# A change to a kernel

A Trainium2 kernel in raw Bass. Each change is traced through the code before it is run; then its result is given, and at the end why.

## The inputs

From the reference program:

~~~python
D_MODEL = 1024
BATCH = 1
SEQ = 512
DEPTH = 2
GRID_W = 64
CTX_LEN = 256
N_MIXERS = 3
DN_ALPHA = (2 * DEPTH) ** 0.25
DN_BETA = (8 * DEPTH) ** -0.25
LN_EPS = 1e-5
RK_HEAD = 64
RK_HEADS = D_MODEL // RK_HEAD
RK_DECAY_LORA = 64
RK_ICLR_LORA = 64
RK_GATE_LORA = 128
RK_DECAY_SCALE = math.exp(-0.5)
RK_GN_EPS = 64e-5
POOL_WINDOWS = (2, 4, 8, 16)
POOL_GROUP = D_MODEL // len(POOL_WINDOWS)
GDN_HEAD = 128
GDN_HEADS = D_MODEL // GDN_HEAD
GDN_CONV = 4
GDN_CHUNK = 64
GDN_NORM_EPS = 1e-6
GDN_IN = 4 * D_MODEL + 4 * GDN_HEADS
D_FF = 2816
N_EXPERTS = 8
TOP_K = 2
D_FF_EXPERT = 1408
N_RWKV_LAYERS = len(range(0, DEPTH, N_MIXERS))
N_POOL_LAYERS = len(range(1, DEPTH, N_MIXERS))
N_GDN_LAYERS = len(range(2, DEPTH, N_MIXERS))
N_DENSE_LAYERS = len(range(0, DEPTH, 2))
N_MOE_LAYERS = len(range(1, DEPTH, 2))
DEPTH_2 = 1
HEAD_DIM = 64
MIX_WIDTH = D_MODEL
WIDTH_A = MIX_WIDTH // 2
WIDTH_B = MIX_WIDTH - WIDTH_A
N_HEADS_A = WIDTH_A // HEAD_DIM
CONV_WIDTH = 3
def setup_inputs(seed=0):
    out = dict(first_inputs(seed))
    for name, value in second_inputs(seed + 1).items():
        if name != "x":
            out[name + "_2"] = value
    return out
def setup_inputs(seed=0):
    import zlib
    import numpy as np
    out = dict(_drawn_inputs(seed))
    spreads = {}
    factors = {'ctx': 5.675,
     'c_ctx': 5.844,
     'rk_w1': 3.408,
     'rk_w2': 3.507,
     'rk_k_k': 6.218,
     'rk_lnx_g': 3.09,
     'rk_lnx_b': 8.0,
     'moe_router_b': 5.662,
     'norm1_g_2': 3.198,
     'q_norm_a_2': 8.0,
     'k_norm_a_2': 8.0,
     'q_norm_b_2': 8.0,
     'k_norm_b_2': 8.0,
     'lambda_q1_2': 3.799,
     'lambda_k1_2': 3.555,
     'lambda_q2_2': 4.277,
     'lambda_k2_2': 3.64,
     'conv_b_2': 5.056}
    for name, (base, spread) in spreads.items():
        noise = np.random.default_rng([zlib.crc32(name.encode()), seed]).standard_normal(out[name].shape)
        drawn = base * np.exp(spread * noise) if base else spread * noise
        out[name] = jnp.asarray(drawn.astype(out[name].dtype))
    for name, factor in factors.items():
        out[name] = (out[name] * factor).astype(out[name].dtype)
    return out
~~~

## The kernel

This version passes the check below. Parts that the changes do not touch are left out, as marked.

~~~python
from contextlib import ExitStack
import numpy as np
from concourse import mybir
from concourse.bass import AP, IndirectOffsetOnAxis, ds
F32 = mybir.dt.float32
I32 = mybir.dt.int32
F32R = mybir.dt.float32r
ALU = mybir.AluOpType
ACT = mybir.ActivationFunctionType
AX = mybir.AxisListType.X
P = 128
D = 1024
KT = D // P
SEQ = 512
# ... lines 15 to 20 left out
NE = 8
FE = 1408
ET = FE // P
TT = SEQ // P
# ... lines 25 to 37 left out
SLOTS = 3
SLOT = FT * P
# ... lines 40 to 58 left out
class Marks:
    def __init__(self, sem, names, first=0):
        self.sem, self.names, self.next, self.first = sem, list(names), 0, first
        assert len(set(self.names)) == len(self.names)
    def at(self, name, it=0):
        return it * len(self.names) + self.names.index(name) + (1 + self.first)
    def trips(self, it):
        return it * len(self.names) + self.first
    def begin(self, eng):
        eng.sem_inc(self.sem, self.first)
    def did(self, name):
        assert self.names[self.next % len(self.names)] == name, (name, self.names[self.next % len(self.names)])
        self.next += 1
        return self.sem, 1
class Ring:
    def __init__(self, nc, ctx):
        self.all = ctx.enter_context(nc.sbuf_tensor("w_ring", [P, SLOTS * SLOT], F32))
        self.buf = [self.all[:, s * SLOT:(s + 1) * SLOT] for s in range(SLOTS)]
        self.loaded = [ctx.enter_context(nc.semaphore(f"w_loaded{s}")) for s in range(SLOTS)]
        self.used = [ctx.enter_context(nc.semaphore(f"w_used{s}")) for s in range(SLOTS)]
        self.drained = [ctx.enter_context(nc.semaphore(f"ps_drained{s}")) for s in range(SLOTS)]
        self.rounded = [ctx.enter_context(nc.semaphore(f"w_rounded{s}")) for s in range(SLOTS)]
        self.split = [ctx.enter_context(nc.semaphore(f"w_split{s}")) for s in range(SLOTS)]
        self.splits = [0] * SLOTS
        self.fills = [0] * SLOTS
        self.drains = [0] * SLOTS
# ... lines 85 to 94 left out
    def __init__(self, nc, ctx, ring, name, width):
        self.nc, self.ring, self.width = nc, ring, width
        hi, lo = (ctx.enter_context(nc.sbuf_tensor(f"sb_{q}_{name}", [P, SLOTS, width], F32R)) for q in ("hi", "lo"))
        self.hi, self.lo = ([t[:, s, :] for s in range(SLOTS)] for t in (hi, lo))
    def leading(self, act, s, trip):
        act.wait_ge(self.ring.loaded[s], (self.ring.fills[s] + trip + 1) * 16)
        self.nc.scalar.activation(self.hi[s], self.ring.buf[s][:, 0:self.width], ACT.Copy).then_inc(
            self.ring.rounded[s], 1)
    def rest(self, dve, s, trip):
        dve.wait_ge(self.ring.rounded[s], self.ring.splits[s] + trip + 1)
        w = self.ring.buf[s][:, 0:self.width]
        self.nc.vector.tensor_tensor(self.lo[s], w, self.hi[s].bitcast(F32), ALU.subtract).then_inc(self.ring.split[s], 1)
# ... lines 107 to 131 left out
    def __init__(self, kernel, ctx, name, up=FT):
        self.nc, self.ring, self.name, self.UP = kernel.nc, kernel.ring, name, up
        self.hi, self.lo = ([ctx.enter_context(self.nc.sbuf_tensor(f"sb_{q}_{name}{i}", [P, 2 * KT * P], F32R)) for i in range(2)]
                            for q in ("hi", "lo"))
        self.w_hi, self.w_lo, self.half, self.x_hi, self.x_lo = (
            kernel.sem(f"{name}_{q}") for q in ("weights_leading", "weights_rest", "half_used", "hidden_leading", "hidden_rest"))
# ... lines 138 to 143 left out
    def leading(self, act, item):
        n, at, width = self.where(item)
        before = item - 2
        if 0 <= before:
            if before >= self.UP and (before - self.UP) % 2 == 0:
                act.wait_ge(self.half, (before - self.UP) // 2 + 1)
            else:
                self.chunk_used(act, self.where(before)[0])
        act.wait_ge(self.ring.loaded[n % SLOTS], (self.ring.fills[n % SLOTS] + n // SLOTS + 1) * 16)
        self.nc.scalar.activation(self.hi[item % 2][:, 0:width], self.ring.buf[n % SLOTS][:, at:at + width], ACT.Copy).then_inc(
            self.w_hi, 1)
    def rest(self, dve, item):
        n, at, width = self.where(item)
        dve.wait_ge(self.w_hi, item + 1)
        self.nc.vector.tensor_tensor(self.lo[item % 2][:, 0:width], self.ring.buf[n % SLOTS][:, at:at + width],
                                     self.hi[item % 2][:, 0:width].bitcast(F32), ALU.subtract).then_inc(self.w_lo, 1)
    def up(self, pe, ps, n, hi, lo, entered=None):
# ... lines 161 to 197 left out
class Entry:
    def __init__(self, kernel, ctx, name, src, own, gamma, beta, layer, scale, shift, SQ, R, H, HH=None, HL=None):
        self.k, self.nc, self.src, self.own, self.SQ, self.R, self.H, self.HH, self.HL = kernel, kernel.nc, src, own, SQ, R, H, HH, HL
        self.gamma, self.beta, self.center = gamma, beta, beta is not None
        self.by, self.plus = (kernel.mod[:, layer, at:at + KT, 0] for at in (scale, shift))
        self.cols = kernel.sb(ctx, name + "_cols", 2, KT)
        self.squares = range(KT if self.center else 5)
        center = self.center
        self.pe_m = kernel.marks(name + "_pe", ["mean"] * center + ["var"])
        self.pool_m = kernel.marks(name + "_pool", ["s45"] * center)
        self.act_m = kernel.marks(name + "_act", [f"q{k}" for k in self.squares] + ["root"] + [f"h{k}" for k in range(1, KT, 2)] * (HH is not None)
                                  + [f"x{k}" for k in range(KT)] * (center and HH is not None))
        self.dve_m = kernel.marks(name + "_dve", (["s01", "s23", "s03"] + [f"c{k}" for k in range(KT)] if center else
                                                  ["q7", "q6", "s67", "q5", "s57"]) + ["by"] + ["scaled"] * center + ["plus", "rec"]
                                  + [x for k in range(KT + 2) for x in [f"n{k}"] * (k < KT) + [f"h{k - 2}"] * (k >= 2 and k % 2 == 0)]
                                   * (HH is not None))
    def pool(self):
        if self.center:
            self.nc.gpsimd.tensor_tensor(self.SQ[:, 2, :], self.src[:, 4, :], self.src[:, 5, :], ALU.add).then_inc(
                *self.pool_m.did("s45"))
    def tensor(self, pe, idle=None):
        ps, src, SQ, mean = self.k.ps, self.src, self.SQ, self.k.con("mean")
# ... lines 220 to 222 left out
                    pe.wait_ge(self.pool_m.sem, self.pool_m.at("s45"))
                if x == 3:
                    pe.wait_ge(self.dve_m.sem, self.dve_m.at("s03"))
# ... lines 226 to 231 left out
            pe.wait_ge(self.dve_m.sem, self.dve_m.at("s57"))
# ... lines 233 to 236 left out
        S, dve_m, act_m = self.nc.scalar, self.dve_m, self.act_m
# ... lines 238 to 242 left out
        act.wait_ge(self.pe_m.sem, self.pe_m.at("var"))
# ... lines 244 to 246 left out
    def scalar(self, act, weights):
        S, dve_m, act_m = self.nc.scalar, self.dve_m, self.act_m
        self.scalar_sums(act, weights)
        for k in range(KT):
            act.wait_ge(dve_m.sem, dve_m.at(f"n{k}"))
            S.activation(self.HH[:, k, :], self.own[:, k, :], ACT.Identity, bias=self.cols[:, 1, k:k + 1],
                         scale=self.cols[:, 0, k:k + 1]).then_inc(self.k.s_hi, 1)
            if k % 2:
                S.activation(self.H[:, k, :], self.own[:, k, :], ACT.Identity, bias=self.cols[:, 1, k:k + 1],
                             scale=self.cols[:, 0, k:k + 1]).then_inc(*act_m.did(f"h{k}"))
        if self.center:
            for k in range(KT):
                S.activation(self.k.X[:, k, :], self.own[:, k, :], ACT.Identity, bias=self.beta[:, k:k + 1],
                             scale=self.gamma[:, k:k + 1]).then_inc(*act_m.did(f"x{k}"))
    def vector_sums(self, dve, weights):
        V, SQ, R, src, own, dve_m, act_m, ps = (self.nc.vector, self.SQ, self.R, self.src, self.own, self.dve_m, self.act_m, self.k.ps)
# ... lines 263 to 265 left out
            dve.wait_ge(dve_m.sem, dve_m.at("s23"))
            V.tensor_tensor(SQ[:, 0, :], SQ[:, 0, :], SQ[:, 1, :], ALU.add).then_inc(*dve_m.did("s03"))
            dve.wait_ge(self.pe_m.sem, self.pe_m.at("mean"))
# ... lines 269 to 284 left out
        dve.wait_ge(act_m.sem, act_m.at("root"))
        V.reciprocal(R[:, :], R[:, :]).then_inc(*dve_m.did("rec"))
        dve.wait_ge(dve_m.sem, dve_m.at("rec"))
    def vector(self, dve, weights):
        V, R, src, own, dve_m, act_m = self.nc.vector, self.R, self.src, self.own, self.dve_m, self.act_m
        self.vector_sums(dve, weights)
        def whole(k):
            if k % 2:
                dve.wait_ge(act_m.sem, act_m.at(f"h{k}"))
            else:
                dve.wait_ge(self.k.s_hi, self.k.parted + k + 1)
# ... lines 296 to 298 left out
            V.tensor_tensor(self.HL[:, k, :], self.H[:, k, :], self.HH[:, k, :].bitcast(F32), ALU.subtract).then_inc(self.k.s_lo, 1)
        for k in range(KT + 2):
            if k < KT:
# ... lines 302 to 307 stand in the diff
def over_chunks(eng, n, body):
    trips = n // SLOTS
# ... lines 310 to 321 left out
def project(pe, ring, ps, n, m_tiles, k_tiles, moving, width=BANK, between=None):
# ... lines 323 to 332 left out
class Kernel:
    def __init__(self, nc, A):
        self.nc, self.A = nc, A
        self.ctx = ExitStack()
        self.held = []
    def sb(self, ctx, name, *shape):
        return ctx.enter_context(self.nc.sbuf_tensor("sb_" + name, [P, *shape], F32))
    def right(self, ctx, name):
        return ctx.enter_context(self.nc.sbuf_tensor("sb_" + name, [P, KT, SEQ], F32, side="right"))
    def before(self, name, *shape):
        with self.nc.sbuf_tensor(f"sb_{name}", [P, *shape], F32) as early:
            pass
        return early
    def shared(self, ctx, name, *shape):
        with self.nc.sbuf_tensor(f"sb_{name}", [P, *shape], F32) as whole:
            pass
        return whole, ctx.enter_context(self.nc.sbuf_tensor(f"sb_{name}_rest", [P, *shape], F32R))
    def marks(self, name, names, first=0):
        return Marks(self.sem(name), names, first)
    def sem(self, name):
        sem = self.nc.alloc_semaphore(name=name)
        self.held.append(sem)
        return sem
# ... lines 356 to 359 left out
    def col(self, name, i=0, n=1):
        a = COLS[name][0] + i
        return self.par[:, a:a + n]
    def con(self, name, i=0, n=P):
        a = CONST[name][0] + i
        return self.cst[:, a:a + n] if a < KEPT else self.masks[:, a - KEPT:a - KEPT + n]
    def keep_warm(self, pe, bank, products):
        for _ in range(products):
            pe.matmul(self.ps[:, bank, :], self.con("ones"), self.cst[:, 0:BANK], start=True, stop=True)
# ... lines 369 to 375 left out
            self.mod = self.sb(ctx, "mod", 3, 48, 2)
            self.tiny = self.sb(ctx, "tiny", 8)
            self.cs = self.sb(ctx, "c_silu", 3, KT, 2)
            self.ps = ctx.enter_context(nc.psum_tensor("ps", [P, 8, BANK], F32))
# ... lines 380 to 413 left out
        nc, A, ring, ps, mod = self.nc, self.A, self.ring, self.ps, self.mod
        S, V, G = nc.scalar, nc.vector, nc.gpsimd
        NR, NADA = KT // 2, 8
        R = SEQ // GRID_W
# ... lines 418 to 422 left out
        dve_m = self.marks("mix_dve", [f"{q}{k}" for q in ("xw", "xa", "xk", "xv") for k in range(KT)] + ["xr"])
        pe_m = self.marks("mix_pe", [f"{q}{k}" for q in ("w", "a") for k in range(KT)] + ["g"])
        act_m = self.marks("mix_act", ["w", "a", "g"])
        pool_m = self.marks("mix_pool", ["xg"])
# ... lines 427 to 653 left out
        nc, A, ring, ps = self.nc, self.A, self.ring, self.ps
        V, S, G = nc.vector, nc.scalar, nc.gpsimd
# ... lines 656 to 868 left out
                            pool.wait_ge(f_pe.sem, f_pe.at("norm", p))
# ... lines 870 to 951 left out
                            pe.wait_ge(o_act.sem, o_act.at("root", p - 2))
# ... lines 953 to 961 left out
                                    pe.wait_ge(f_act.sem, f_act.at("root", p + 2))
# ... lines 963 to 997 left out
                        def at(d):
                            return slice(chunk_at(n, d), chunk_at(n, d) + CH)
# ... lines 1000 to 1006 left out
                                pe.wait_ge(f_pool.sem, f_pool.at("R", p))
# ... lines 1008 to 1161 left out
                            act.wait_ge(o_pe.sem, o_pe.at("var", p))
# ... lines 1163 to 1221 left out
                                    dve.wait_ge(f_pool.sem, f_pool.at("R", p - 1))
# ... lines 1223 to 1227 left out
                            dve.wait_ge(f_act.sem, f_act.at("root", p))
# ... lines 1229 to 1239 left out
                            dve.wait_ge(o_pe.sem, o_pe.at("mean", p))
                            return V.tensor_tensor(YS[:, 1, :], YS[:, 0, :], ps[:, 6, :], ALU.subtract)
                        lo, hi = OUT_CUTS[int(x[3])]
                        dve.wait_ge(o_act.sem, o_act.at("root", p))
# ... lines 1244 to 1295 left out
    def residual(self, name, src, n, m_tiles, k_tiles, moving, layer, gate, alpha, load_x=None, parts=False):
        with ExitStack() as st:
            split = None
            if parts:
                split = Split(self.nc, st, self.ring, name, m_tiles * k_tiles * P)
                split.whole = [moving(k) for k in range(k_tiles)]
                split.x_hi, split.x_lo = (st.enter_context(self.nc.sbuf_tensor(f"sb_{name}_{q}", [P, k_tiles, SEQ], F32R))
# ... lines 1303 to 1309 left out
    def residual_block(self, name, src, n, m_tiles, k_tiles, moving, layer, gate, alpha, load_x, split):
        nc, ring, ps, X = self.nc, self.ring, self.ps, self.X
        T = X if alpha is None else self.T
        V = nc.vector
# ... lines 1314 to 1316 left out
        with nc.Block() as block:
            @block.sync
            def _(sp):
                if load_x is not None:
                    sp.dma_start(X[:, :, :], load_x).then_inc(s_x, 16)
                if split:
                    for c in range(SLOTS, n):
                        sp.wait_ge(ring.used[c % SLOTS], ring.used_at(c % SLOTS, c // SLOTS - 1))
                        sp.dma_start(ring.buf[c % SLOTS][:, 0:width], src[c]).then_inc(ring.loaded[c % SLOTS], 16)
                else:
                    load_chunks(sp, ring, src, n, width)
            @block.tensor
            def _(pe):
                if split:
                    self.keep_warm(pe, 5, 4)
                    split.project(pe, ps, n, m_tiles, k_tiles, lambda k: split.x_hi[:, k, :], lambda k: split.x_lo[:, k, :],
                                  (self.s_lo, self.parted))
                else:
                    project(pe, ring, ps, n, m_tiles, k_tiles, moving)
                if name == "wout":
                    self.keep_warm(pe, 6, 2)
# ... lines 1338 to 1354 left out
            def _(dve):
                if split:
                    for k in range(k_tiles):
                        dve.wait_ge(self.s_hi, self.parted + k + 1)
                        V.tensor_tensor(split.x_lo[:, k, :], split.whole[k], split.x_hi[:, k, :].bitcast(F32),
                                        ALU.subtract).then_inc(self.s_lo, 1)
# ... lines 1361 to 1364 left out
                def body(s, trip, c):
# ... lines 1366 to 1368 left out
                    for m in range(m_tiles):
                        t = T[:, ds(c * m_tiles + m, 1), :].rearrange("p a n -> p (a n)")
                        g = self.mod[:, layer, ds(c * m_tiles + (gate + m), 1), 0:1].rearrange("p a b -> p (a b)")
                        last = V.scalar_tensor_tensor(out=t, in0=ps[:, 2 * s + m, :], scalar=g, in1=t,
# ... lines 1373 to 1462 stand in the diff
        nc, A, ring, ps, H, X, mod = self.nc, self.A, self.ring, self.ps, self.H, self.X, self.mod
        S, V = nc.scalar, nc.vector
# ... lines 1465 to 1471 left out
        with ExitStack() as st:
            HID, REST = self.shared(st, "hid", FT, SEQ)
            G, ACC = self.sb(st, "silu", SLOTS, SEQ), self.sb(st, "ada_acc", 2, BANK)
            AW = [H[:, 4 * i:4 * i + 4, :].rearrange("p k n -> p (k n)") for i in range(2)]
# ... lines 1476 to 1480 left out
            def ada_scale(dve, j):
                if j >= 2:
                    dve.wait_ge(s_asum, j - 1)
                for kt in range(KT):
                    if kt % 4 == 0:
                        dve.wait_ge(s_aw[kt // 4], 16 * (j + 1))
                    w, scale = AW[kt // 4][:, kt % 4 * BANK:kt % 4 * BANK + BANK], self.cs[:, 1 + j // 12, kt, 0:1]
# ... lines 1488 to 1501 left out
            def ada_add(dve, j):
                layer, at = 1 + j // 12, 4 * (j % 12)
# ... lines 1504 to 1507 left out
            FEAT = st.enter_context(nc.sbuf_tensor("sb_ffn_features", [P, 2 * KT, SEQ], F32R))
            HH, HL = FEAT[:, 0:KT, :], FEAT[:, KT:2 * KT, :]
# ... lines 1510 to 1535 left out
                def _(pool):
                    enter.pool()
                    with pool.Fori(0, ITEMS + 2) as i:
                        pool.dma_start(self.A["x_rows"][ds(i * P, P), :], self.A["zeros"][:, 0:D]).then_inc(s_zero, 16)
                    with pool.Fori(NE, ITEMS) as i:
                        pool.dma_start(self.A["y_rows"][ds(i * P, P), :], self.A["zeros"][:, 0:D]).then_inc(s_zero, 16)
                    pool.wait_ge(s_zero, 16 * (ITEMS + 2 + ITEMS - NE))
# ... lines 1543 to 1611 left out
        self.T = self.right(self.t, "t_again")
    def pool(self):
        nc, ring, ps, X, T = self.nc, self.ring, self.ps, self.X, self.T
        V, S = nc.vector, nc.scalar
        R, WIDE = SEQ // GRID_W, GRID_W + 2 * PADW
# ... lines 1617 to 1620 left out
        dve_m = self.marks("pool_dve", [f"n{k}" for k in order] + [x for g in groups for x in
                                                                  [f"s{g}.{i}" for i in range(g + 1)] + [f"mean{g}", f"pooled{g}"]] + ["gps"])
        act_m = self.marks("pool_act", [f"h{k}" for k in order] + [f"x{k}" for k in order])
        Q = self.B0
        with ExitStack() as st:
# ... lines 1626 to 1633 left out
            with nc.Block() as block:
                @block.sync
                def _(sp):
                    sp.dma_start(ring.buf[0][:, 0:2048], self.A["w_pool"]).then_inc(s_w, 16)
                @block.gpsimd
                def _(pool):
                    enter.pool()
                    for at in (0, PADW + GRID_W):
                        nc.gpsimd.memset(pad[:, :, :, at:at + PADW], 0.0).then_inc(s_zero, 1)
# ... lines 1643 to 1669 left out
                def _(dve):
# ... lines 1671 to 1676 left out
                    for g in groups:
# ... lines 1678 to 1694 left out
                        last.then_inc(*dve_m.did(f"mean{g}"))
# ... lines 1696 to 1700 left out
                    V.tensor_tensor(gps[:, :], self.col("pscale", 0, 8), self.mod[:, 1, 16:24, 0], ALU.mult).then_inc(
                        *dve_m.did("gps"))
                    mine("gps")
                    dve.wait_ge(s_a, KT)
                    for x, m in enumerate(order):
# ... lines 1706 to 1712 stand in the diff
            self.items = st.enter_context(self.nc.sbuf_tensor("sb_items", [P, ITEMS + 2], I32))
            self.gates = self.sb(st, "gates", TT, 2)
            self.experts()
            self.collect()
        self.norm("ln11", self.T, self.col("lng", 24, 8), self.col("lnb", 24, 8), 1, 8, 0)
    def token_rows(self, buf, t):
        return buf[:, 2 * t:2 * t + 2, :].rearrange("p a n -> p (a n)")
    def experts(self):
        nc, A, ring, ps, H = self.nc, self.A, self.ring, self.ps, self.H
# ... lines 1722 to 1733 stand in the diff
        assert ROUND % SLOTS == 0 and KT * 2 * HCOL == SLOT and ET * YCOL == SLOT
        HTB = (3, 4, 3)
# ... lines 1736 to 1744 left out
        pe_m = trip_marks("moe_pe", [f"up{c}" for c in range(5)] + ["t0", "up5", "up6", "t1", "up7", "t2", "x0", "x1"]
                          + [f"down{j}" for j in range(DOWN)])
        act_m = trip_marks("moe_act", [f"silu{c}" for c in range(5)] + ["t0", "silu5", "silu6", "t1", "silu7", "t2", "x0", "x1"]
                           + [f"y{j}" for j in range(DOWN)])
        dve_m = trip_marks("moe_dve", [f"hid{c}" for c in range(5)] + ["t0", "hid5", "hid6", "t1", "hid7", "t2", "x0", "x1"])
        pool_m = trip_marks("moe_pool", ["y_written"])
        s_picked, s_first_hi, s_first_t = self.sem("moe_first_turned"), self.sem("moe_first_rounded"), self.sem("moe_first_copied")
        mark_of = [f"up{c}" if c < UP else f"down{c - UP}" for c in range(ROUND)]
        with ExitStack() as st:
            def parted(name, *shape):
                return (st.enter_context(nc.sbuf_tensor(f"sb_{name}_{q}", [P, *shape], F32R)) for q in ("hi", "lo"))
# ... lines 1756 to 1762 stand in the diff
            cmp, eq = (YO[:, i * spare:(i + 1) * spare].rearrange("p (t a b) -> p t a b", t=TT, a=NE) for i in range(2))
            pick = YO[:, 2 * spare:2 * spare + TT * P].rearrange("p (t n) -> p t n", t=TT)
            rank, E, Z, mx, first, second, sel, row, tmp, tmp2, tmp3, tmp4, jump = (
                self.sb(st, n, TT, NE) for n in ("rank", "rexp", "rz", "rmx", "sel1", "sel2", "sel", "rrow", "rtmp", "rtmp2",
                                                 "rtmp3", "rtmp4", "rjump"))
            rowf = self.sb(st, "rowf", TT, 2)
            rw, rb, low = self.sb(st, "rw", KT * NE), self.sb(st, "rb", NE), G[:, 1, 0:NE * NE]
# ... lines 1770 to 1775 stand in the diff
            def slot_at(c, i):
                return c % SLOTS, i * TURN + c // SLOTS
            def raw_at(c, i):
                return c % RAW, i * (ROUND // RAW) + c // RAW
            with nc.Block() as block:
# ... lines 1781 to 1822 left out
                def _(pe):
# ... lines 1824 to 1828 left out
                    def turn_hidden(b, i):
                        pe.wait_ge(dve_m.sem, dve_m.at(f"hid{min(UP - 1, ((4 * b + 4) * P - 1) // HCOL)}", i))
                        for k in range(4 * b, min(4 * b + 4, ET)):
                            last = pe.transpose(ps[:, HTB[b], (k % 4) * P:(k % 4 + 1) * P], HR[:, k * P:(k + 1) * P],
                                                self.con("id"))
                        last.then_inc(*pe_m.did(f"t{b}"))
                    def three(out, x_hi, x_lo, w_hi, w_lo, first, end):
# ... lines 1836 to 1848 stand in the diff
                            n = 2 * t + g
                            if n >= 4:
                                pe.wait_ge(s_ht, n - 3)
                            for k in range(4):
# ... lines 1853 to 1858 stand in the diff
                            last = pe.matmul(ps[:, 7, t * NE:(t + 1) * NE], before[:, :] if u == t else self.con("ones"),
                                             sel[:, u, :], start=(u == 0), stop=(u == t))
                    for u in range(TT):
                        last = pe.matmul(ps[:, 7, TT * NE:(TT + 1) * NE], self.con("ones"), sel[:, u, :],
# ... lines 1863 to 1866 left out
                    pe.wait_ge(route.sem, route.at("pick"))
# ... lines 1868 to 1874 left out
                    pe.wait_ge(route.sem, route.at("items"))
# ... lines 1876 to 1914 left out
                def _(act):
                    def leading(c, i):
                        s, at = slot_at(c, i)
                        r, n = raw_at(c, i)
                        act.wait_ge(loaded[r], (n + 1) * 16)
                        S.activation(WH[:, s, :], raw[r], ACT.Copy).then_inc(rounded[s], 1)
# ... lines 1921 to 1927 stand in the diff
                    act.wait_ge(route.sem, route.at("shift"))
                    S.activation(E[:, :, :], Z[:, :, :], ACT.Exp).then_inc(s_exp, 1)
# ... lines 1930 to 1936 stand in the diff
                                     ACT.Copy).then_inc(s_first_hi, 1)
                    act.wait_ge(route.sem, route.at("items"))
                    n = count(act)
# ... lines 1940 to 1965 left out
                def _(dve):
# ... lines 1967 to 1969 left out
                    def rest(c, i, between=None):
                        s, at = slot_at(c, i)
                        dve.wait_ge(rounded[s], at + 1)
                        if between is not None:
                            rest_of(c, i, slice(0, SLOT // 2))
                            between()
                        rest_of(c, i, slice(SLOT // 2 if between is not None else 0, SLOT)).then_inc(parts[s], 1)
                    def x_rest(half):
                        b = ps[:, XB[half], :].rearrange("p (k n) -> p k n", n=P)
                        return V.tensor_tensor(XL[:, 4 * half:4 * half + 4, :], b, XH[:, 4 * half:4 * half + 4, :].bitcast(F32),
                                               ALU.subtract)
                    def mine(name):
# ... lines 1982 to 1991 stand in the diff
                    other = L[:, :, :].unsqueeze(2).broadcast_to(full)
                    own = L[:, :, :].unsqueeze(3).broadcast_to(full)
                    V.tensor_tensor(cmp[:, :, :, :], other, own, ALU.is_gt).then_inc(*did("gt"))
                    V.tensor_tensor(eq[:, :, :, :], other, own, ALU.is_equal).then_inc(*did("eq"))
                    mine("eq")
                    tie = low[:, :].rearrange("p (a b) -> p a b", b=NE).unsqueeze(1).broadcast_to(full)
                    V.tensor_tensor(eq[:, :, :, :], eq[:, :, :, :], tie, ALU.mult).then_inc(*did("eqlow"))
                    mine("eqlow")
                    V.tensor_tensor(cmp[:, :, :, :], cmp[:, :, :, :], eq[:, :, :, :], ALU.add).then_inc(*did("beats"))
                    mine("beats")
                    V.tensor_reduce(rank[:, :, :], cmp[:, :, :, :], AX, ALU.add).then_inc(*did("rank"))
                    mine("rank")
                    V.tensor_scalar(first[:, :, :], rank[:, :, :], 0.5, None, ALU.is_lt).then_inc(*did("first"))
                    V.tensor_scalar(sel[:, :, :], rank[:, :, :], 1.5, None, ALU.is_lt).then_inc(*did("sel"))
                    mine("sel")
                    V.tensor_tensor(second[:, :, :], sel[:, :, :], first[:, :, :], ALU.subtract).then_inc(*did("second"))
# ... lines 2008 to 2083 left out
                    with dve.Fori(0, n) as i:
# ... lines 2085 to 2102 left out
                        for c in range(UP + 1, ROUND):
                            rest((c + 2) % ROUND, i + (c + 2) // ROUND)
                @block.gpsimd
                def _(pool):
                    for m in (pe_m, act_m, dve_m, pool_m):
# ... lines 2108 to 2113 stand in the diff
                        for c in range(2):
                            nc.gpsimd.indirect_dma_start(
                                A["x_rows"], IndirectOffsetOnAxis(ap=self.row_at[:, t, c:c + 1], axis=0),
# ... lines 2117 to 2120 left out
                    with pool.Fori(0, n) as i:
# ... lines 2122 to 2127 left out
                        pool.sem_inc(*pool_m.did("y_written"))
    def collect(self):
        nc, A, ps, T, X = self.nc, self.A, self.ps, self.T, self.X
# ... lines 2131 to 2137 left out
            def _(pool):
                for t in range(TT):
                    for c, buf in enumerate((YA, YB)):
                        nc.gpsimd.indirect_dma_start(
                            self.token_rows(buf, t), None, A["y_rows"],
                            IndirectOffsetOnAxis(ap=self.row_at[:, t, c:c + 1], axis=0)).then_inc(s_in[t], 16)
            @block.scalar
            def _(act):
                S.activation(T[:, :, :], X[:, :, :], ACT.Copy, scale=ALPHA).then_inc(s_t, 1)
# ... lines 2147 to 2405 left out
                def _(sp):
                    for t in range(TT):
                        if t >= 2:
                            sp.wait_ge(dve_m.sem, dve_m.at(f"b{last_of(t - 2, 0)}.1"))
                        if t:
                            self.first_bias(sp, GT2[t % 2], s_g[t % 2], t, GW)
                    sp.wait_ge(pe_m.sem, pe_m.at(f"s{U - 1}"))
                    sp.wait_ge(dve_m.sem, dve_m.at(f"b{U - 1}.1"))
                    self.first_weights(sp, self.A["w_out"], 2 * KT * P)
# ... lines 2415 to 2619 left out
                def _(pe):
                    enter.tensor(pe)
                    for c in range(FT):
                        flow.up(pe, ps, c, lambda k: HH[:, k, :], lambda k: HL[:, k, :], (self.s_lo, self.parted))
                    for c in range(KT):
                        flow.down(pe, ps, c, hidden_hi, hidden_lo)
                @block.gpsimd
                def _(pool):
                    for q in (*cv, *hid):
                        pool.sem_inc(q, 1)
                    nc.gpsimd.memset(UP[:, :, :, :], 0.0).then_inc(s_z, 1)
# ... lines 2631 to 2823 left out
~~~

## The check

Each version is built for the chip and then run in the instruction-level simulator with its race detector on. The run must end, and the outputs must be finite and agree with the reference within bounds. A version can fail by a data race, a semaphore race, a deadlock, NaN or inf, wrong values, a read of memory that it has not written, or a refusal by the build. The simulator fills memory that was never written with NaN and refuses most reads of bytes that still belong to an earlier tile. The race detector takes semaphore waits and drains, with what follows from them, as order. Queue order serves between TensorE's matmuls and transposes, except in the row-tile case below; on another engine it does not order a compute instruction's write after an earlier compute instruction's read, whatever the distance. It also counts as data races, when nothing orders them, two engines on one PSUM bank and 32-partition quadrant, reads included; two matmuls from different row tiles of one tiling mode into one bank and quadrant; and two Pool instructions in which different Q7 cores both read or both write the same 16 partitions, the cores being counted from each operand's start partition. A wait on an engine's compute instruction covers its earlier compute instructions. Most reads of SBUF or PSUM bytes last written under another tensor's name are refused, padding included.

## Change 1, to the kernel above

~~~diff
--- before.py
+++ after.py
@@ -302,6 +302,65 @@
                 V.tensor_tensor(own[:, k, :], src[:, k, :], R[:, :], ALU.mult).then_inc(*dve_m.did(f"n{k}"))
             if k >= 2:
                 whole(k - 2)
+class Norm:
+    def __init__(self, kernel, src, gamma, beta, layer, scale, shift, SQ, R):
+        self.k, self.nc, self.src, self.gamma, self.beta, self.SQ, self.R = kernel, kernel.nc, src, gamma, beta, SQ, R
+        self.layer, self.scale, self.shift = layer, scale, shift
+        tiles = range(KT)
+        self.pe_m, self.act_m, self.dve_m, self.pool_m = (Marks(sem, names, at) for sem, names, at in zip(kernel.norm_sems, (
+            ["mean", "var"], [f"q{k}" for k in tiles] + ["root"] + [f"x{k}" for k in tiles],
+            ["s01", "s23", "s03"] + [f"c{k}" for k in tiles] + ["rec"] + [f"n{k}" for k in tiles] + [f"h{k}" for k in tiles],
+            ["s45"]), kernel.normed))
+        kernel.normed = [at + len(m.names) for at, m in zip(kernel.normed, (self.pe_m, self.act_m, self.dve_m, self.pool_m))]
+    def pool(self):
+        self.nc.gpsimd.tensor_tensor(self.SQ[:, 2, :], self.src[:, 4, :], self.src[:, 5, :], ALU.add).then_inc(
+            *self.pool_m.did("s45"))
+    def tensor(self, pe, idle):
+        ps, src, SQ, mean = self.k.ps, self.src, self.SQ, self.k.con("mean")
+        for x, part in enumerate((src[:, 6, :], src[:, 7, :], SQ[:, 2, :], SQ[:, 0, :])):
+            if x == 2:
+                pe.wait_ge(self.pool_m.sem, self.pool_m.at("s45"))
+            if x == 3:
+                pe.wait_ge(self.dve_m.sem, self.dve_m.at("s03"))
+            last = pe.matmul(ps[:, 6, :], mean, part, start=(x == 0), stop=(x == 3))
+        last.then_inc(*self.pe_m.did("mean"))
+        for k in range(KT):
+            pe.wait_ge(self.act_m.sem, self.act_m.at(f"q{k}"))
+            last = pe.matmul(ps[:, 7, :], mean, SQ[:, k, :], start=(k == 0), stop=(k == KT - 1))
+        last.then_inc(*self.pe_m.did("var"))
+        self.k.keep_warm(pe, 5, idle)
+    def scalar(self, act, weights):
+        S, src, dve_m, act_m = self.nc.scalar, self.src, self.dve_m, self.act_m
+        for k in range(KT):
+            act.wait_ge(dve_m.sem, dve_m.at(f"c{k}"))
+            S.activation(self.SQ[:, k, :], src[:, k, :], ACT.Square).then_inc(*act_m.did(f"q{k}"))
+        weights()
+        act.wait_ge(self.pe_m.sem, self.pe_m.at("var"))
+        S.activation(self.R[:, :], self.k.ps[:, 7, :], ACT.Sqrt, bias=self.k.tiny[:, 0:1]).then_inc(*act_m.did("root"))
+        for k in range(KT):
+            act.wait_ge(dve_m.sem, dve_m.at(f"n{k}"))
+            S.activation(self.k.X[:, k, :], src[:, k, :], ACT.Identity, bias=self.beta[:, k:k + 1],
+                         scale=self.gamma[:, k:k + 1]).then_inc(*act_m.did(f"x{k}"))
+    def vector(self, dve, weights):
+        V, src, SQ, R, ps, dve_m, act_m = self.nc.vector, self.src, self.SQ, self.R, self.k.ps, self.dve_m, self.act_m
+        for a, b in ((0, 1), (2, 3)):
+            V.tensor_tensor(SQ[:, a // 2, :], src[:, a, :], src[:, b, :], ALU.add).then_inc(*dve_m.did(f"s{a}{b}"))
+        dve.wait_ge(dve_m.sem, dve_m.at("s23"))
+        V.tensor_tensor(SQ[:, 0, :], SQ[:, 0, :], SQ[:, 1, :], ALU.add).then_inc(*dve_m.did("s03"))
+        dve.wait_ge(self.pe_m.sem, self.pe_m.at("mean"))
+        for k in range(KT):
+            V.tensor_tensor(src[:, k, :], src[:, k, :], ps[:, 6, :], ALU.subtract).then_inc(*dve_m.did(f"c{k}"))
+        weights()
+        dve.wait_ge(act_m.sem, act_m.at("root"))
+        V.reciprocal(R[:, :], R[:, :]).then_inc(*dve_m.did("rec"))
+        dve.wait_ge(dve_m.sem, dve_m.at("rec"))
+        for k in range(KT):
+            V.tensor_tensor(src[:, k, :], src[:, k, :], R[:, :], ALU.mult).then_inc(*dve_m.did(f"n{k}"))
+        mod = self.k.mod
+        for k in range(KT):
+            dve.wait_ge(act_m.sem, act_m.at(f"x{k}"))
+            V.tensor_scalar(self.k.H[:, k, :], self.k.X[:, k, :], mod[:, self.layer, self.scale + k, 0:1],
+                            mod[:, self.layer, self.shift + k, 0:1], ALU.mult, ALU.add).then_inc(*dve_m.did(f"h{k}"))
 def with_next(n, s, trip, c, f):
     if not isinstance(c, int) or c + 1 < n:
         f((s + 1) % SLOTS, trip + (s == SLOTS - 1))
@@ -1373,90 +1432,23 @@
                                                       op0=ALU.mult, op1=ALU.add)
                     last.then_inc(ring.drained[s], 1)
                 over_chunks(dve, n, body)
-    def norm(self, name, src, gamma, beta, layer, scale, shift, center=True):
-        nc, ps, X, H, mod = self.nc, self.ps, self.X, self.H, self.mod
-        V, S = nc.vector, nc.scalar
-        tiles = range(KT)
-        squares = tiles if center else range(5)
-        pe_m, act_m, dve_m, pool_m = (Marks(sem, names, at) for sem, names, at in zip(self.norm_sems, (
-            ["mean"] * center + ["var"], [f"q{k}" for k in squares] + ["root"] + [f"x{k}" for k in tiles] * center,
-            ["s01", "s23", "s03"] * center + [f"c{k}" for k in tiles] * center
-            + ["gs", "q7", "q6", "s67", "q5", "s57"] * (not center) + ["rec"] + [f"n{k}" for k in tiles] + [f"h{k}" for k in tiles],
-            ["s45"] * center), self.normed))
-        self.normed = [at + len(m.names) for at, m in zip(self.normed, (pe_m, act_m, dve_m, pool_m))]
+    def norm(self, name, src, gamma, beta, layer, scale, shift):
         with ExitStack() as st:
             SQ, R = self.sb(st, name + "sq", KT, SEQ), self.sb(st, name + "r", SEQ)
-            gs = self.sb(st, name + "gs", KT)
-            with nc.Block() as block:
-                if center:
-                    @block.gpsimd
-                    def _(pool):
-                        nc.gpsimd.tensor_tensor(SQ[:, 2, :], src[:, 4, :], src[:, 5, :], ALU.add).then_inc(*pool_m.did("s45"))
+            whole = Norm(self, src, gamma, beta, layer, scale, shift, SQ, R)
+            with self.nc.Block() as block:
+                @block.gpsimd
+                def _(pool):
+                    whole.pool()
                 @block.tensor
                 def _(pe):
-                    if center:
-                        for x, part in enumerate((src[:, 6, :], src[:, 7, :], SQ[:, 2, :], SQ[:, 0, :])):
-                            if x == 2:
-                                pe.wait_ge(pool_m.sem, pool_m.at("s45"))
-                            if x == 3:
-                                pe.wait_ge(dve_m.sem, dve_m.at("s03"))
-                            last = pe.matmul(ps[:, 6, :], self.con("mean"), part, start=(x == 0), stop=(x == 3))
-                        last.then_inc(*pe_m.did("mean"))
-                    for k in squares:
-                        pe.wait_ge(act_m.sem, act_m.at(f"q{k}"))
-                        last = pe.matmul(ps[:, 7, :], self.con("mean"), SQ[:, k, :], start=(k == 0), stop=(k == KT - 1))
-                    if not center:
-                        pe.wait_ge(dve_m.sem, dve_m.at("s57"))
-                        last = pe.matmul(ps[:, 7, :], self.con("mean"), SQ[:, 7, :], start=False, stop=True)
-                    last.then_inc(*pe_m.did("var"))
-                    self.keep_warm(pe, 5, 14)
+                    whole.tensor(pe, 14)
                 @block.scalar
                 def _(act):
-                    for k in squares:
-                        if center:
-                            act.wait_ge(dve_m.sem, dve_m.at(f"c{k}"))
-                        S.activation(SQ[:, k, :], src[:, k, :], ACT.Square).then_inc(*act_m.did(f"q{k}"))
-                    act.wait_ge(pe_m.sem, pe_m.at("var"))
-                    S.activation(R[:, :], ps[:, 7, :], ACT.Sqrt, bias=self.tiny[:, 0:1] if center else self.tiny[:, 2:3]).then_inc(
-                        *act_m.did("root"))
-                    if center:
-                        for k in tiles:
-                            act.wait_ge(dve_m.sem, dve_m.at(f"n{k}"))
-                            S.activation(X[:, k, :], src[:, k, :], ACT.Identity, bias=beta[:, k:k + 1],
-                                         scale=gamma[:, k:k + 1]).then_inc(*act_m.did(f"x{k}"))
+                    whole.scalar(act, lambda: None)
                 @block.vector
                 def _(dve):
-                    if center:
-                        for a, b in ((0, 1), (2, 3)):
-                            V.tensor_tensor(SQ[:, a // 2, :], src[:, a, :], src[:, b, :], ALU.add).then_inc(*dve_m.did(f"s{a}{b}"))
-                        dve.wait_ge(dve_m.sem, dve_m.at("s23"))
-                        V.tensor_tensor(SQ[:, 0, :], SQ[:, 0, :], SQ[:, 1, :], ALU.add).then_inc(*dve_m.did("s03"))
-                        dve.wait_ge(pe_m.sem, pe_m.at("mean"))
-                        for k in tiles:
-                            V.tensor_tensor(src[:, k, :], src[:, k, :], ps[:, 6, :], ALU.subtract).then_inc(
-                                *dve_m.did(f"c{k}"))
-                    else:
-                        V.tensor_tensor(gs[:, :], gamma, mod[:, layer, scale:scale + KT, 0], ALU.mult).then_inc(
-                            *dve_m.did("gs"))
-                        for k, total in ((7, None), (6, "s67"), (5, "s57")):
-                            V.tensor_tensor(SQ[:, k, :], src[:, k, :], src[:, k, :], ALU.mult).then_inc(*dve_m.did(f"q{k}"))
-                            if total:
-                                dve.wait_ge(dve_m.sem, dve_m.at(f"q{k}"))
-                                V.tensor_tensor(SQ[:, 7, :], SQ[:, 7, :], SQ[:, k, :], ALU.add).then_inc(*dve_m.did(total))
-                    dve.wait_ge(act_m.sem, act_m.at("root"))
-                    V.reciprocal(R[:, :], R[:, :]).then_inc(*dve_m.did("rec"))
-                    dve.wait_ge(dve_m.sem, dve_m.at("rec"))
-                    for k in tiles:
-                        dst = src if center else H
-                        V.tensor_tensor(dst[:, k, :], src[:, k, :], R[:, :], ALU.mult).then_inc(*dve_m.did(f"n{k}"))
-                    for k in tiles:
-                        if center:
-                            dve.wait_ge(act_m.sem, act_m.at(f"x{k}"))
-                        else:
-                            dve.wait_ge(dve_m.sem, dve_m.at(f"n{k}"))
-                        V.tensor_scalar(H[:, k, :], X[:, k, :] if center else H[:, k, :],
-                                        mod[:, layer, scale + k, 0:1] if center else gs[:, k:k + 1],
-                                        mod[:, layer, shift + k, 0:1], ALU.mult, ALU.add).then_inc(*dve_m.did(f"h{k}"))
+                    whole.vector(dve, lambda: None)
     def rwkv_out(self):
         self.residual("wo", self.A["w_o"], 4, 2, KT, lambda k: self.B0[:, k, :], 0, 16, ALPHA, load_x=self.A["xT"], parts=True)
     def ffn(self):
@@ -1706,7 +1698,6 @@
                         dve.wait_ge(s_pe, x + 1)
                         V.scalar_tensor_tensor(out=T[:, m, :], in0=ps[:, m, :], scalar=gps[:, m:m + 1], in1=T[:, m, :],
                                                op0=ALU.mult, op1=ALU.add)
-        self.norm("ln10", T, self.col("lng", 16, 8), self.col("lnb", 16, 8), 1, 32, 24)
     def moe(self):
         with ExitStack() as st:
             self.row_at = st.enter_context(self.nc.sbuf_tensor("sb_row_at", [P, TT, 2], I32))
@@ -1722,12 +1713,12 @@
         HT, EXTRA = self.T, ITEMS - NE
         s_rc, s_l, s_pre, s_tr, s_ht, s_spread = (self.sem(q) for q in (
             "router_in", "logits", "prefix", "h_turned", "h_rows", "rows_spread"))
-        route = self.marks("router_dve", ["number", "lg", "gt", "eq", "eqlow", "beats", "rank", "first", "sel", "second", "max", "shift",
+        route = self.marks("router_dve", ["number", "flat", "lg", "gt", "eq", "eqlow", "beats", "rank", "first", "sel", "second", "max", "shift",
                                           "pre", "cnt", "pick", "gtc", "nt", "excl", "start", "fixed", "end", "total", "ge",
                                           "past", "of", "held", "capped", "items", "later", "later128", "base", "over", "row", "jump",
                                           "moved", "ra0", "ra1", "rb0", "rb1", "rows",
                                           "num", "den", "rec", "gate", "ga0", "ga1", "gb0", "gates"])
-        s_exp, s_number = self.sem("router_exp"), self.sem("row_numbers")
+        s_exp, s_number, s_lt = self.sem("router_exp"), self.sem("row_numbers"), self.sem("logits_turned")
         V, S = nc.vector, nc.scalar
         UP, DOWN = FE // HCOL, D // YCOL
         ROUND = UP + DOWN
@@ -1756,7 +1747,11 @@
             XI = self.sb(st, "x_in", D)
             G, HR = self.sb(st, "esilu", 2, HCOL), self.sb(st, "hid_rows", FE)
             YO = self.sb(st, "y_rows_out", D)
-            (XH, XL), (HH, HL), (WH, WL) = parted("x_feat", KT, P), parted("hid_feat", 12, P), parted("moe_w", SLOTS, SLOT)
+            (XH, XL), (HH, HL) = parted("x_feat", KT, P), parted("hid_feat", 12, P)
+            with nc.sbuf_tensor("sb_moe_w_first", [P, SLOT], F32):
+                SQ = self.before("moe_squares", KT + 1, SEQ)
+            WH, WL = parted("moe_w", SLOTS, SLOT)
+            whole = Norm(self, self.T, self.col("lng", 16, 8), self.col("lnb", 16, 8), 1, 32, 24, SQ[:, 0:KT, :], SQ[:, KT, :])
             raw = [*ring.buf, *(t[:, :, :].rearrange("p k n -> p (k n)")[:, 0:SLOT] for t in (self.B0, self.H, self.T))]
             L = self.sb(st, "logit", TT, NE)
             spare = TT * NE * NE
@@ -1770,6 +1765,7 @@
             before, steps = G[:, 0, 0:P], self.sb(st, "steps", 4 + ITEMS)
             cnt, nt, start, end, base = (self.sb(st, n, NE) for n in ("rcntx", "rnt", "rstart", "rend", "rbase"))
             c3, c8 = self.sb(st, "c3", NE, 3), G[:, 1, NE * NE:2 * NE * NE].rearrange("p (a b) -> p a b", a=NE)
+            flat = HR[:, 2 * P:2 * P + SEQ]
             ge = HR[:, 0:EXTRA * NE].rearrange("p (a b) -> p a b", b=NE)
             it = self.sb(st, "ritem", ITEMS + 2)
             number = HR[:, EXTRA * NE:EXTRA * NE + P]
@@ -1836,13 +1832,13 @@
                         pe.matmul(out, x_lo, w_hi, start=first, stop=False)
                         pe.matmul(out, x_hi, w_lo, start=False, stop=False)
                         return pe.matmul(out, x_hi, w_hi, start=False, stop=end)
-                    self.keep_warm(pe, 5, 4)
+                    whole.tensor(pe, 2)
                     pe.wait_ge(s_rc, 80)
-                    pe.matmul(ps[:, 7, 0:P], self.con("ones"), before[:, :], start=True, stop=True).then_inc(s_number, 1)
-                    for t in range(TT):
-                        for k in range(KT):
-                            last = pe.matmul(ps[:, 6, t * NE:(t + 1) * NE], H[:, k, t * P:(t + 1) * P],
-                                             rw[:, k * NE:(k + 1) * NE], start=(k == 0), stop=(k == KT - 1))
+                    pe.matmul(ps[:, 0, 0:P], self.con("ones"), before[:, :], start=True, stop=True).then_inc(s_number, 1)
+                    self.keep_warm(pe, 5, 3)
+                    for k in range(KT):
+                        pe.wait_ge(whole.dve_m.sem, whole.dve_m.at(f"h{k}"))
+                        last = pe.matmul(ps[0:NE, 4, :], rw[:, k * NE:(k + 1) * NE], H[:, k, :], start=(k == 0), stop=(k == KT - 1))
                     last.then_inc(s_l, 1)
                     for t in range(TT):
                         for g in range(2):
@@ -1853,6 +1849,12 @@
                                 last = pe.transpose(ps[:, n % 4, k * P:(k + 1) * P], H[:, 4 * g + k, t * P:(t + 1) * P],
                                                     self.con("id"))
                             last.then_inc(s_tr, 1)
+                            if n == 1:
+                                pe.wait_ge(route.sem, route.at("flat"))
+                                for u in range(TT):
+                                    last = pe.matmul(ps[:, 6, u * NE:(u + 1) * NE], flat[0:NE, u * P:(u + 1) * P],
+                                                     self.con("id")[0:NE, 0:NE], start=True, stop=True)
+                                last.then_inc(s_lt, 1)
                     pe.wait_ge(route.sem, route.at("sel"))
                     for t in range(TT):
                         for u in range(t + 1):
@@ -1921,7 +1923,8 @@
                     def ahead(c, i):
                         act.wait_ge(pe_m.sem, pe_m.at(mark_of[c - 1], i) if c else pe_m.at(mark_of[ROUND - 1], i - 1))
                         leading((c + 2) % ROUND, i + (c + 2) // ROUND)
-                    leading(0, 0)
+                    whole.scalar(act, lambda: leading(0, 0))
+                    leading(1, 0)
                     for g in range(4):
                         act.wait_ge(s_tr, g + 1)
                         S.activation(HT[:, g, :], ps[:, g % 4, :], ACT.Copy).then_inc(s_ht, 1)
@@ -1930,7 +1933,6 @@
                     for g in range(4, 8):
                         act.wait_ge(s_tr, g + 1)
                         S.activation(HT[:, g, :], ps[:, g % 4, :], ACT.Copy).then_inc(s_ht, 1)
-                    leading(1, 0)
                     for half in range(2):
                         act.wait_ge(s_picked, half + 1)
                         S.activation(XH[:, 4 * half:4 * half + 4, :], ps[:, XB[half], :].rearrange("p (k n) -> p k n", n=P),
@@ -1982,10 +1984,12 @@
                         dve.wait_ge(route.sem, route.at(name))
                     did = route.did
                     full = [P, TT, NE, NE]
+                    whole.vector(dve, lambda: rest(0, 0))
                     dve.wait_ge(s_number, 1)
-                    V.tensor_copy(number, ps[:, 7, 0:P]).then_inc(*did("number"))
-                    rest(0, 0)
+                    V.tensor_copy(number, ps[:, 0, 0:P]).then_inc(*did("number"))
                     dve.wait_ge(s_l, 1)
+                    V.tensor_copy(flat[0:NE, :], ps[0:NE, 4, :]).then_inc(*did("flat"))
+                    dve.wait_ge(s_lt, 1)
                     V.tensor_tensor(L[:, :, :], ps[:, 6, 0:TT * NE].rearrange("p (t e) -> p t e", e=NE),
                                     rb[:, :].unsqueeze(1).broadcast_to([P, TT, NE]), ALU.add).then_inc(*did("lg"))
                     mine("lg")
@@ -2108,6 +2112,7 @@
                         m.begin(pool)
                     for q in parts:
                         pool.sem_inc(q, RAW // SLOTS)
+                    whole.pool()
                     pool.wait_ge(route.sem, route.at("rows"))
                     pool.wait_ge(s_ht, 8)
                     for t in range(TT):
~~~

### Trace

**Step 1. The diff, hunk by hunk.**
- Hunk 1 adds class `Norm`: the centred norm as per-engine methods. It uses PSUM banks 6 (mean), 7 (variance) and 5 (`keep_warm`), with marks built on `kernel.norm_sems`.
- Hunk 2 reduces `norm` to a wrapper over `Norm`. The `center=False` branch and `gs` go.
- Hunk 3 removes the `ln10` norm from `pool()`.
- Hunk 4 adds the route mark `flat` after `number`, and the semaphore `s_lt`.
- Hunk 5 places `SQ` at `before("moe_squares", KT + 1, SEQ)` above a temporary `[P, SLOT]`, allocates `WH, WL` afterwards, and builds `whole` on `self.T`.
- Hunk 6 adds `flat = HR[:, 2 * P:2 * P + SEQ]`.
- Hunk 7 (PE) runs `whole.tensor(pe, 2)`, moves `number` from bank 7 to bank 0, and puts transposed logits in bank 4 rows 0 to 7.
- Hunk 8 (PE) adds four small matmuls into bank 6 after transpose group 1, incrementing `s_lt`.
- Hunks 9 and 10 (ACT) run `whole.scalar` with `leading(0, 0)` inside, and move `leading(1, 0)` up.
- Hunk 11 (DVE) runs `whole.vector` with `rest(0, 0)` inside, then copies `number` from bank 0, copies `flat` from bank 4, and waits `s_lt`.
- Hunk 12 (Pool) adds `whole.pool()`.

**Step 2. Mark counts.** Do the names match the `did` order? DVE issues s01, s23, s03, c0..c7, rec, n0..n7, h0..h7: 28 names in that order. ACT issues q0..q7, root, x0..x7: 17. PE: mean, var. Pool: s45. The old centred lists were the same, and `normed` advances by those lengths, with ln10 built before ln11. `did` asserts each name, and the order agrees.

**Step 3. The scratch under WH.** With `FT` at 2816 / 128 = 22, `SLOT` is 2816 floats, 11264 bytes. If the freed space is reused from the same base, `moe_squares` covers bytes 11264 to 29696 of `WH`, which spans 33792 bytes. Slot 0 is bytes 0 to 11264, so `leading(0, 0)` during the norm misses it. Slot 1 ends at 22528; `R = SQ[:, KT, :]` sits at 27648 to 29696, in slot 2.

`leading(1, 0)` overwrites squares 0 to 5. By then ACT has waited `var`, which covers the PE reads of all eight squares, and n7, which covers the DVE writes and its reads of `R`. Slot 1 and later slot 2 are therefore ordered against the scratch. `WL` lies past `WH`, so `rest(0, 0)` writes clear of it.

**Step 4. T and H.** `HT` is `self.T`, the source of the norm. ACT reads `src[:, g, :]` in x{g} and later writes `HT[:, g, :]`; ACT queue order alone does not order that write after the read. The chain is: DVE waits x7 before h7, PE waits h7 before the transposes, and ACT waits `s_tr`. That closes it. Pool reads T[4], T[5] for s45; PE waits s45 before mean, and DVE waits mean before c4. That is ordered too. H tiles are written by DVE h{k}, and PE waits h{k} before each logit matmul, so the transposes follow h7. The waits on the DMA loads into raw buffers H and T are in omitted lines.

**Step 5. `flat` in HR.** It occupies columns 256 to 768. `number` starts at `EXTRA * NE` and runs 128 columns. `ITEMS` is not printed, so exact separation is not computed; an EXTRA of up to 16 would keep it below 256. The matmul `flat[0:NE, ...]` against `id[0:NE, 0:NE]` has K = 8 on both sides from partition 0 and gives [128, 8]: legal. DVE writes those bytes under the HR name before `flat` is marked, and PE waits `route.at("flat")`.

**Step 6. Banks 6, 7 and 4.** Bank 7: ACT's `root` reads it, and PE rewrites it only after `sel`, which follows `root` through n{k} and h{k}. Bank 6: DVE c7 reads it, and PE rewrites it after `flat`. Bank 4: the logits finish with `s_l`, and DVE reads after waiting it. Once `flat` is copied, later writes to bank 4 by `turn_hidden` wait on hidden marks, far downstream. These three hold.

**Step 7. Bank 0.** The new line `pe.matmul(ps[:, 0, 0:P], self.con("ones"), before[:, :], ...)` increments `s_number`. DVE reads it by `V.tensor_copy(number, ps[:, 0, 0:P])`, issued after the whole of `whole.vector`, thus after h7. What does PE write to bank 0 next? The transposes: `ps[:, n % 4, k * P:(k + 1) * P]` with n = 2t + g.

First trip, t = 0, g = 0, n = 0: the guard `if n >= 4` is false, so no wait, and bank 0 columns 0 to 512 are written. Is DVE's copy known to be over by then? PE's waits since the number matmul are h0 to h7 only. h7 is the DVE instruction before the copy, so it covers earlier DVE work and not the copy. `last.then_inc(s_l, 1)` is an increment by PE, not a wait. The wait on `route.at("flat")`, which would cover `number`, comes under `if n == 1`, after the group n = 0 has been issued.

The middle trip n = 4 waits `s_ht` 1, and n = 7 waits `s_ht` 4; neither reaches back to n = 0.

**Step 8. Could some other edge order it?** ACT's `HT` copies come after `s_tr`, so after the transpose. `s_rc` is waited before the number matmul. All lines from `s_l` to the transpose are printed, and none waits on `route.at("number")`. Before the change, `number` lay in bank 7, whose next write came after `sel`, so this overlap is new. The Trainium skill's PSUM page says the hardware does not arbitrate a TensorE write against a VectorE read in the same bank and quadrant; columns 0 to 128 even coincide exactly here. In time the copy may well finish first, since PE still has the last logit matmul to run, but no semaphore establishes it.

**Step 9. Remaining places.** Deadlock: DVE waits `s_l`, PE waits `flat` after n = 1, and DVE reaches `flat` without needing a later PE step. ACT's `leading(0, 0)` needs only the load, and DVE's `rest(0, 0)` needs only that. ACT reaches its `var` wait afterwards. No cycle appears. `whole.pool()` precedes Pool's wait on `rows`, so s45 is supplied.

**Step 10. Weighing.** The aliasing of the scratch, T and the other banks is ordered by printed waits. The transpose of group n = 0 into bank 0 against the DVE read of `number` has no order on any schedule, so the race detector should report it. Values would probably be right and nothing hangs, so a data race on PSUM bank 0 is the expected first failure.

Verdict before the run: it fails with a data race (chance of passing: 4 in 100).

### Result

The version failed with a data race.

~~~text
PsumBankConflict: PSUM bank conflict (core 0): PE WRITE(ps) and the earlier DVE READ(ps) both use PSUM bank 0, partitions 0-31, and nothing orders them: the earlier instruction is DVE instruction #1895 and engine PE is only synchronized with DVE instructions through #1894.
Prior Instruction I-22439 : DVE TensorCopy wait:S[row_numbers]>=1 out=[dt.float32@sb_hid_rows_set+56:[[1408, 128], [1, 128]]] in=[dt.float32@ps_set:[[4096, 128], [1, 128]]]  update:S[router_dve]++1
Current Instruction I-21639 :  PE Matmult out=[dt.float32@ps_set:[[4096, 128], [1, 128]]] in=[dt.float32@sb_consts_set:[[896, 128], [1, 128]], dt.float32@sb_hm_set:[[4096, 128], [1, 128]]] start_tensor_calc=True stop_tensor_calc=True is_transpose=True tile_size=(128, 128) tile_position=(0, 0) 
~~~

## Trying a fix

Steps 7 and 8 found this fault: DVE #1895 is the `number` copy from bank 0, and #1894 is h7, the last DVE instruction that PE has waited for before transpose group n = 0. A repair can supply a PE wait on `number` there.

~~~diff
--- before.py
+++ after.py
@@ -1841,4 +1841,5 @@
                         last = pe.matmul(ps[0:NE, 4, :], rw[:, k * NE:(k + 1) * NE], H[:, k, :], start=(k == 0), stop=(k == KT - 1))
                     last.then_inc(s_l, 1)
+                    pe.wait_ge(route.sem, route.at("number"))
                     for t in range(TT):
                         for g in range(2):
~~~

The wait covers DVE's read of bank 0 before any transpose writes there. It cannot deadlock on printed lines: DVE reaches the copy after h7 and needs only `s_number`, which PE raised before the logits. The next increment, `flat`, follows `number` on DVE, so the count is safe. The remaining risk is a second fault behind the first, chiefly in the omitted DMA waits or in the reused scratch under `WH`. Chance of passing: 85 in 100.

The patched version passed the check.

The pass confirms that the wait for `number` orders the copy before transpose group 0, and shows no deadlock in the simulator; a chip did not run the patched version. The patch cures the fault and gives up the overlap of group 0 with that copy. Another place to mend is the number product itself: issued after PE's wait for h7 into bank 7, it would follow `root`'s read, and on the printed lines PE next writes that bank after `sel`. That version was not run.

## Why change 1 failed

The deciding rule is that two engines on one PSUM bank and quadrant, reads included, need an order between them. The check states it, and the Trainium skill's PSUM page describes the hazard. Before the change the wait for `sel`, which covers the earlier `number` copy, protected bank 7. That page says such a collision raises an error and mostly corrupts the read, so a run on a chip is at fault whenever the two accesses overlap in time.

The trace in hindsight. Step 7 decided it: it listed PE's waits between the number matmul and group n = 0 and asked whether any of them covers the copy itself. Step 8 closed the other routes.

The scratch arithmetic of step 3 (11264, 29696, 33792) and the counts 28 and 17 of step 2 recount correctly.

Step 5 left `EXTRA` open. The message places `number` at `sb_hid_rows` offset 56; as `EXTRA * NE`, that gives EXTRA = 7, so it spans 56 to 184, clear of `flat` at 256.

Step 6's claim about later writes to bank 4 rested partly on left-out lines, and step 4 named omitted load waits. The patched version's pass speaks for both in the simulator.

To carry over. When a change moves a PSUM result to another bank or delays its reader, find the next PE write to that bank in the quadrants that are read, and check that a wait, direct or through another engine, orders it after the reader itself; a wait on the reader engine's preceding instruction does not.
